# A change to a kernel

A Trainium2 kernel in raw Bass. Each change is traced through the code before it is run; then its result is given, and at the end why.

## The inputs

From the reference program:

~~~python
D_MODEL = 1024
BATCH = 1
SEQ = 512
DEPTH = 1
HEAD_DIM = 64
N_HEADS_TOTAL = D_MODEL // HEAD_DIM
A_HEADS = N_HEADS_TOTAL // 4
B_HEADS = 3 * N_HEADS_TOTAL // 8
C_HEADS = N_HEADS_TOTAL - A_HEADS - B_HEADS
C_KV_HEADS = 2
C_GROUP = C_HEADS // C_KV_HEADS
A_QK_DIM = HEAD_DIM // 2
A_V_DIM = HEAD_DIM
MOBA_BLOCK = 256
MOBA_TOPK = 3
MOBA_QCHUNK = 32
WINDOW = 128
DENSE_QBLOCK = 128
ALIBI_MAX = 8.0
A_Q_W = A_HEADS * 2 * A_QK_DIM
A_K_W = A_HEADS * 2 * A_QK_DIM
A_V_W = A_HEADS * A_V_DIM
B_W = B_HEADS * HEAD_DIM
C_Q_W = C_HEADS * HEAD_DIM
C_KV_W = C_KV_HEADS * HEAD_DIM
IN_WIDTH = A_Q_W + A_K_W + A_V_W + 3 * B_W + C_Q_W + 2 * C_KV_W
MIX_WIDTH = A_V_W + B_W + C_Q_W
PEER_HEADS = 8
PEER_NKEYS = 128
PEER_N = PEER_NKEYS * PEER_NKEYS
PEER_TOPK = 16
PEER_QDIM = 256
PEER_CHUNK = 128
N_MOD = 6
EPS = 1e-6
kernel_name = "hymba_diff_moba_swa_peer_adaln"
_drawn_inputs = setup_inputs
def setup_inputs(seed: int = 0) -> dict:
    key = jax.random.key(seed)
    ks = jax.random.split(key, 20)
    f32 = jnp.float32
    D = D_MODEL
    def nrm(k, shape, scale):
        return jax.random.normal(k, shape, f32) * scale
    return {
        "x": nrm(ks[0], (BATCH, SEQ, D), 1.0),
        "c": nrm(ks[1], (BATCH, D), 1.0),
        "norm1_g": 1.0 + nrm(ks[2], (DEPTH, D), 0.02),
        "norm2_g": 1.0 + nrm(ks[3], (DEPTH, D), 0.02),
        "w_ada": nrm(ks[4], (DEPTH, D, N_MOD * D), 0.5 * D ** -0.5),
        "b_ada": nrm(ks[5], (DEPTH, N_MOD * D), 0.02),
        "w_in": nrm(ks[6], (DEPTH, D, IN_WIDTH), D ** -0.5),
        "w_out": nrm(ks[7], (DEPTH, MIX_WIDTH, D), MIX_WIDTH ** -0.5),
        "lam_q1": nrm(ks[8], (DEPTH, A_QK_DIM), 0.1),
        "lam_k1": nrm(ks[9], (DEPTH, A_QK_DIM), 0.1),
        "lam_q2": nrm(ks[10], (DEPTH, A_QK_DIM), 0.1),
        "lam_k2": nrm(ks[11], (DEPTH, A_QK_DIM), 0.1),
        "subln_g": 1.0 + nrm(ks[12], (DEPTH, A_V_DIM), 0.02),
        "sinks": nrm(ks[13], (DEPTH, C_HEADS), 0.5),
        "peer_wq": nrm(ks[14], (DEPTH, D, PEER_HEADS * PEER_QDIM), D ** -0.5),
        "peer_keys": nrm(ks[15], (DEPTH, PEER_HEADS, 2, PEER_NKEYS, PEER_QDIM // 2), (PEER_QDIM // 2) ** -0.5),
        "peer_u": nrm(ks[16], (DEPTH, PEER_N, D), D ** -0.5),
        "peer_v": nrm(ks[17], (DEPTH, PEER_N, D), (PEER_HEADS * PEER_TOPK) ** -0.5),
        "final_g": 1.0 + nrm(ks[18], (D,), 0.02),
    }
def setup_inputs(seed=0):
    import zlib
    import numpy as np
    out = dict(_drawn_inputs(seed))
    spreads = {}
    factors = {'norm1_g': 8.0,
     'norm2_g': 8.0,
     'b_ada': 3.997,
     'lam_q1': 64.0,
     'lam_k1': 64.0,
     'lam_q2': 6.187,
     'lam_k2': 8.0,
     'subln_g': 8.0,
     'sinks': 64.0,
     'peer_wq': 3.691,
     'peer_keys': 3.719,
     'peer_u': 4.102,
     'peer_v': 3.717,
     'final_g': 8.142}
    for name, (base, spread) in spreads.items():
        noise = np.random.default_rng([zlib.crc32(name.encode()), seed]).standard_normal(out[name].shape)
        drawn = base * np.exp(spread * noise) if base else spread * noise
        out[name] = __import__('jax').numpy.asarray(drawn.astype(out[name].dtype))
    for name, factor in factors.items():
        out[name] = (out[name] * factor).astype(out[name].dtype)
    return out
~~~

## The kernel

This version passes the check below. Parts that the changes do not touch are left out, as marked.

~~~python
import numpy as np
import concourse.bass as bass
from concourse import mybir
from contextlib import ExitStack
P = 128
D, S = 1024, 512
KD = D // P
NT = S // P
HD = 64
NA, NB, NCH = 4, 6, 6
CG = NCH // 2
NHEADS = NA + NB + NCH
# ... lines 13 to 16 left out
GT = 1
DT = S - GT * P
GB = 32
# ... lines 20 to 47 left out
Q_TILES = [0, 1, 4, 5, 6, 10, 11, 12]
# ... lines 49 to 76 left out
def peer_block_kernel(nc, x, c_col, norm1_col, w_ada, b_ada, w_in, w_out, lam_vecs, subln_row, sinks_row,
# ... lines 78 to 81 left out
    with ctx:
# ... lines 83 to 88 left out
        def at(name, kib, shape, dt=f32):
            return nc.alloc_sbuf_tensor_at(name, shape, dt, offset=base + int(kib * 1024))
        x_sb = at("x_sb", 0, [P, NT, D])
        square = at("square", 16, [P, NT, D])
        h1_hi = at("h1_hi", 16, [P, KD, S], f32r)
        h1 = at("h1", 32, [P, KD, S])
        h1_lo = at("h1_lo", 32, [P, KD, S], f32r)
# ... lines 96 to 99 left out
        oT_lo = [at(f"oT_lo{j}", kib, [P, KD // 2, P], f32r) for j, kib in enumerate((188, 198))]
        Sb = at("Sb", 84, [P, 6, S])
# ... lines 102 to 104 left out
        qkT = at("qkT", 112, [P, QK_TILES, S])
# ... lines 106 to 109 left out
        g2_row = at("g2_row", 172, [P, D])
        mod_acc = at("mod_acc", 176, [P, 2, 512])
        sh_acc = at("sh_acc", 184, [P, D])
        o_tile = [at(f"o_tile{i}", kib, [P, D]) for i, kib in enumerate((140, 144, 180, 184))]
        o_sq = at("o_sq", 188, [P, NA * HD])
# ... lines 115 to 121 stand in the diff
        oT_last = at("oT_last", 180, [P, KD, P], f32r)
        oT_last_lo = at("oT_last_lo", 140, [P, KD, P], f32r)
        h2 = at("h2", 16, [P, NT, D])
        hT = at("hT", 24, [P, KD, P])
        keys = at("keys", 140, [P, 2 * PH, NKEYS])
# ... lines 127 to 134 stand in the diff
        topp = at("topp", 194, [P, NT, PH, TOPK], u32)
        side_u = at("side_u", 104, [P, 2, NT * PH * TOPK], u32)
        eidx = at("eidx", 197, [P, PH * TOPK], u32)
        gate = at("gate", 198, [P, NT, PH * TOPK])
        onehot = at("onehot", 48, [P, TOPK, PH * TOPK], bf16)
        iota_a = at("iota_a", 52, [P, TOPK, PH * TOPK], bf16)
# ... lines 141 to 153 stand in the diff
        hot_j = at("hot_j", 128, [P, 2, 4, P])
        hot_i = at("hot_i", 132, [P, 2, 4, P])
        w_hi = [at(f"w_hi{j}", kib, [P, 2, DT], f32r) for j, kib in enumerate((128, 194))]
        w_lo = [at(f"w_lo{j}", kib, [P, 2, DT], f32r) for j, kib in enumerate((176, 179))]
        rows = [at(f"row{j}", k, [P, D]) for j, k in enumerate((84, 104, 108, 136, 160, 168,
# ... lines 159 to 161 left out
        w_hi_end = at("w_hi_end", 156, [P, TAIL, DT], f32r)
        w_lo_end = at("w_lo_end", 132, [P, TAIL, DT], f32r)
# ... lines 164 to 166 left out
        dist = sb("dist", [P, S])
# ... lines 168 to 201 left out
        wgt = sb("wgt", [P, 4])
# ... lines 203 to 223 left out
        s_wohi, s_wolo, s_othi = sem("w_out_hi_ready"), sem("w_out_lo_ready"), sem("o_hi_ready")
# ... lines 225 to 229 left out
        s_dv = sem("vector_steps")
# ... lines 231 to 242 left out
        s_hhi, s_hT = sem("h_hi_ready"), sem("hT_ready")
        s_u, s_v = [sem("u_loaded0"), sem("u_loaded1")], [sem(f"v_loaded{j}") for j in range(4)]
        s_uhi, s_ulo, s_vhi, s_vlo = sem("u_hi_ready"), sem("u_lo_ready"), sem("v_hi_ready"), sem("v_lo_ready")
# ... lines 246 to 251 left out
        s_x2, s_f2, s_fm, s_fs, s_res = (sem(n) for n in ("x2_ready", "x2_squares", "x2_mean", "x2_std", "result_ready"))
        gates = nc.dram_tensor("gates", [DT // GB, P, NCHUNK, GB], f32).ap()
        spill = nc.dram_tensor("spill", [SPILL, P, DT], f32).ap()
        y_bank = [[bank["S0"], bank["S1"]], [bank["S2"], bank["T0"]], [bank["T1"], bank["G"]]]
        def at_end(m):
            return isinstance(m, int) and m >= NCHUNK - TAIL
        def after(eng, s, n):
            if isinstance(n, int) and n < 1:
# ... lines 260 to 266 stand in the diff
            return pair.rearrange("p i (b t) -> p i b t", t=GB)
        def weight_pair(w, w_end, i, c):
            if at_end(i):
# ... lines 270 to 272 left out
        def within(i, last=NCHUNK - 1):
# ... lines 274 to 315 left out
        def done(eng, ins, s):
            tally[s.name] = tally.get(s.name, 0) + 1
            ins.then_inc(s, 1)
            eng.wait_ge(s, tally[s.name])
# ... lines 320 to 338 left out
        SUB_NORM_AT = [LAST[7] + n for n in (6, 10, 16, 17)]
        H2_SLOT = [0, 1, 1, 3]
# ... lines 341 to 348 stand in the diff
            if e < 4:
                eng.wait_ge(s_qfront, e - 1)
# ... lines 351 to 355 left out
        for J, (i, j) in enumerate(JOBS):
            for qt, kk, _, _ in plan[j][1]:
                for n in (TILES.index(qt), TILES.index(kk)):
                    if n not in known:
                        NEEDS[J] = NEEDS.get(J, []) + [n]
                        known.add(n)
            v = {"C": 3, "A": 7, "B": 12}[plan[j][0]]
            if v not in known:
                VALUES[J] = [v]
                known.add(v)
        block = ctx.enter_context(nc.Block())
        @block.tensor
        def _(pe):
# ... lines 369 to 401 left out
            def columns(s, acc):
# ... lines 403 to 411 left out
            columns(1, sh_acc).then_inc(full["G"], 1)
# ... lines 413 to 416 left out
            def first_two():
                banks = [bank["G"], bank["S0"]]
                for j in range(KD + 2):
                    for n in range(2):
# ... lines 421 to 429 left out
                        if 0 <= k < KD:
                            pe.wait_ge(s_h1hi, k + 1)
                            kk = slice(k * P, k * P + P)
# ... lines 433 to 444 left out
            def project(n, part):
# ... lines 446 to 450 left out
                for k in range(2 * part, 2 * part + 2):
                    kk = slice(k * P, k * P + P)
# ... lines 453 to 457 left out
            def project_v(n, part):
# ... lines 459 to 466 left out
                hi = w_in_hi[:, pair, :].rearrange("p a (k c) -> p a k c", k=KD)
                lo = w_in_lo[:, pair, :].rearrange("p a (k c) -> p a k c", k=KD)
# ... lines 469 to 510 left out
            def pv(J):
# ... lines 512 to 522 left out
                place = HD + n * HD if ahead else n * HD
# ... lines 524 to 589 left out
            for J in range(-2, N + 1):
# ... lines 591 to 634 left out
                if J == N - 2:
                    for b, tiles in EARLY_O:
                        o_columns_last(b, tiles)
# ... lines 638 to 652 left out
            def key_scores(e):
# ... lines 654 to 658 left out
                    if e % 4 == 3:
                        mm.then_inc(full[kb[i]], 1)
# ... lines 661 to 675 stand in the diff
                    emptied(("h2T", i, half))
            for e in range(2):
                take(f"S{e}", ("q", e))
                q_passes(e, slice(0, NT - 1)).then_inc(s_qfront, 1)
            for half in range(2):
                h2_columns(NT - 1, half, f"T{(N + 1 + half) % 2}")
            for e in range(2):
                b = f"S{e}"
                for k in range(KD):
                    pe.wait_ge(s_hT, k // 4 + 1)
                    mm = pe.matmul(bank[b][:, (NT - 1) * P:S], wq_raw[:, e, k * P:k * P + P], hT[:, k, :],
# ... lines 687 to 692 left out
            for e in range(2, 2 * PH):
                b = f"S{e % 3}"
                take(b, ("q", e))
                q_passes(e, slice(0, NT)).then_inc(full[b], 1)
                key_scores(e - 1)
            key_scores(2 * PH - 1)
            def a_chunk(i, c, part=range(KD)):
# ... lines 700 to 702 left out
                ps = bank[f"S{c % 2}" if early else f"O{c % 2}"]
                if part[0] == 0:
                    after(pe, s_gelu, i - 1)
                    pe.wait_ge(s_uhi, i + 1)
                    pe.wait_ge(s_ulo, i + 1)
# ... lines 708 to 716 stand in the diff
                a_chunk(i, i)
            for tile in range(NT - GT):
# ... lines 719 to 722 left out
                for n, m in enumerate((key_f[:, tile + GT, 0, :], key_f[:, tile + GT, 1, :], gate[:, tile + GT, :])):
# ... lines 724 to 730 left out
                for tb in range(4 * tile, 4 * tile + 4):
                    for b in range(GB // 4):
                        B = tb * (GB // 4) + b
# ... lines 734 to 742 left out
                for i in BETWEEN[tile + 1][:-1] if tile < NT - GT - 1 else BETWEEN[NT - GT]:
                    a_chunk(i, i)
            a_chunk(EARLY, 0)
            emptied(("cols", NT - GT - 1))
            pe.wait_ge(s_gt, DT // 4)
            pe.wait_ge(s_gelu, EARLY)
            def v_chunk(i, c):
# ... lines 750 to 753 left out
                for t in range(NT - GT):
                    tt = slice(t * P, t * P + P)
# ... lines 756 to 823 left out
        def _(sp):
# ... lines 825 to 843 left out
            for n, (s, first, last) in enumerate(ADA_PIECES):
                if n == 2:
                    sp.dma_start(x_sb[:, :, :], x[0].rearrange("(t p) d -> p t d", p=P)).then_inc(s_x, 16)
# ... lines 847 to 875 left out
            def load_w_out(k, s):
                sp.dma_start(w_outs[k][:, :], w_out[k * P:k * P + P, :]).then_inc(s, 16)
# ... lines 878 to 881 left out
            sp.dma_start(x_sb[:, :, :], x[0].rearrange("(t p) d -> p t d", p=P)).then_inc(s_x, 16)
# ... lines 883 to 950 left out
            for n in range(NT + 1):
# ... lines 952 to 954 left out
                sp.dma_start(out[0, i * P:i * P + P, part], x_sb[:, i, part]).then_inc(s_out, 16)
            sp.wait_ge(s_out, 16 * (NT + 1))
        @block.gpsimd
        def _(pool):
# ... lines 959 to 972 left out
            pool.affine_select(out=dist[:, :], in_=dist[:, :], compare_op=ALU.is_ge, fill=FAR, base=S - P,
                               pattern=[[-1, S]], channel_multiplier=1).then_inc(s_const, 1)
# ... lines 975 to 989 left out
            for i in range(NT):
                pool.wait_ge(s_ms, 2 + i)
                r = slice(NT + i, NT + i + 1)
                pool.tensor_tensor(rstd[:, r], ss[:, r], power[:, 0:1], ALU.pow).then_inc(s_std, 1)
            def wq_low(e):
                pool.wait_ge(s_qhi, e + 1)
                wq_place_free(pool, e)
                pool.tensor_tensor(wq_lo[e % 2][:, :], wq_raw[:, e % 4, :], wq_hi_of(e)[:, :].bitcast(f32),
# ... lines 998 to 1002 left out
            def split_u(i, c):
                if not within(i):
                    return
# ... lines 1006 to 1012 stand in the diff
                    return
                place = place_of(n, c)
# ... lines 1015 to 1019 left out
                pool.tensor_copy(stage[:, place:place + 1], eidx[:, bass.ds(n, 1)]).then_inc(s_stg, 1)
                pool.wait_ge(s_stg, n + 1)
                pool.sem_inc(s_clear, 1)
                for table, slot in ((peer_u, 2 * place), (peer_v, 2 * place + 1)):
                    pool.indirect_dma_start(rows[slot][:, :], None, table[:, :],
                                            bass.IndirectOffsetOnAxis(stage[:, place:place + 1], 0))\
# ... lines 1026 to 1039 left out
        def _(act):
# ... lines 1041 to 1051 left out
            for i in range(NT):
                act.activation(square[:, i, :], x_sb[:, i, :], ACT.Square, accum_out=ss[:, i:i + 1]).then_inc(s_ss, 1)
# ... lines 1054 to 1056 left out
            for i in range(NT):
                act.activation(x_sb[:, i, :], x_sb[:, i, :], ACT.Identity, scale=rstd[:, i:i + 1]).then_inc(s_xn, 1)
            def win_high(n):
# ... lines 1060 to 1062 left out
                act.activation(w_in_hi[:, n % 3, :], w_raw[:, n % 3, :], ACT.Copy).then_inc(s_inhi, 1)
# ... lines 1064 to 1108 left out
            def take_pT(J):
# ... lines 1110 to 1113 left out
                act.activation(pT[:, J % 2, 0:n], ps[:, 0:n], ACT.Copy).then_inc(freeing(("pT", J)), 1)
            def take_oT(i):
                if i >= 1:
                    taken(act, ("y", i - 1, 1))
                for half in range(2):
                    ps = taken(act, ("oT", i, half))
                    act.activation(oT[:, 4 * half:4 * half + 4, :], ps[:, :].rearrange("p (a b) -> p a b", b=P),
                                   ACT.Copy).then_inc(s_othi, 1)
            def take_oT_first(tiles):
                key = ("oT_first", tiles[0])
                ps = taken(act, key)
                act.activation(oT[:, tiles[0]:tiles[-1] + 1, :],
                               ps[:, 0:len(tiles) * P].rearrange("p (a b) -> p a b", b=P), ACT.Copy)\
                   .then_inc(s_othi, 1)
            def take_oT_last(b, tiles):
                ps = taken(act, ("oT_last", b))
                act.activation(oT_last[:, tiles[0]:tiles[-1] + 1, :],
                               ps[:, 0:len(tiles) * P].rearrange("p (a b) -> p a b", b=P), ACT.Copy)\
                   .then_inc(s_othi, 1)
            def out_high(k):
# ... lines 1134 to 1137 left out
                    act.wait_ge(s_wout, 16 * 5)
                    unit_done(act, 19)
# ... lines 1140 to 1152 stand in the diff
                act.wait_ge(s_wq[e % 4], 16 * (e // 4 + 1))
                act.activation(wq_hi_of(e)[:, :], wq_raw[:, e % 4, :], ACT.Copy).then_inc(s_qhi, 1)
            for J in range(-1, N):
# ... lines 1156 to 1180 left out
                if J == TILE_END[0] + 3:
                    for tiles in AB_TILES:
                        take_oT_first(tiles)
# ... lines 1184 to 1204 left out
            def take_scores(g, i):
# ... lines 1206 to 1209 left out
                act.activation(sc[:, n % 8, :], ps[:, :], ACT.Copy).then_inc(freeing(("sc", g, i)), 1)
            def u_high(i, c):
# ... lines 1212 to 1215 left out
                act.activation(u_hi[c % 2][:, :], u_raw[:, c % 2, :], ACT.Copy).then_inc(s_uhi, 1)
            for e in range(2 * PH):
# ... lines 1218 to 1224 left out
                act.activation(qT[:, e % 3, :], ps[:, :], ACT.Copy).then_inc(freeing(("q", e)), 1)
# ... lines 1226 to 1243 left out
            def w_high(i, c):
# ... lines 1245 to 1251 left out
                act.activation(weight_pair(w_hi, w_hi_end, i, c), gate_pair(c), ACT.Copy).then_inc(s_whi, 1)
            def gelu(i, slot, c):
# ... lines 1254 to 1257 left out
                act.activation(a_act[:, bass.ds(slot, 1), :].rearrange("p o t -> p (o t)"),
                               bank[f"S{c % 2}" if early else f"O{c % 2}"][:, 0:DT], ACT.Gelu).then_inc(s_gelu, 1)
# ... lines 1260 to 1282 left out
            for tile in range(NT - GT):
                for tb in range(4 * tile, 4 * tile + 4):
                    i = beside(tb)
                    after(act, s_gst[tb % 2], 16 * (tb // 2))
                    for b in range(GB // 4):
                        act.wait_ge(s_gm, tb * (GB // 4) + b + 1)
# ... lines 1289 to 1294 left out
                    act.wait_ge(s_gt, (tb + 1) * (GB // 4))
# ... lines 1296 to 1324 left out
            def squares(i, half=None):
                part = slice(0, D) if half is None else slice(512 * half, 512 * half + 512)
                to = ss[:, 2 * NT + i:2 * NT + i + 1] if half is None else half_ss[:, 2 * i + half:2 * i + half + 1]
                act.activation(rows[2][:, part], x_sb[:, i, part], ACT.Square, accum_out=to).then_inc(s_f2, 1)
# ... lines 1329 to 1332 left out
            def parts_and_tile(m, c, late, numbers):
                parts(m, c, late, numbers)
                if isinstance(m, int) and m == NCHUNK - AHEAD - 4:
                    act.wait_ge(s_x2, 1)
# ... lines 1337 to 1340 left out
            for i in range(GT, NT):
                for half in range(2):
                    act.wait_ge(s_x2, 2 * i + half)
# ... lines 1344 to 1347 left out
        def _(dve):
            def bcast(ap, shape):
                return ap.to_broadcast(shape)
            for _, maps, scale, slope, _, _, _, _ in plan:
                half = slice(maps[0][2], maps[0][2] + HD)
                place = Q_TILES.index(maps[0][0])
# ... lines 1354 to 1358 left out
            dve.tensor_tensor(c_silu[:, :], c_in[:, :], c_tmp[:, :], ALU.mult).then_inc(s_silu, 1)
# ... lines 1360 to 1379 left out
            def mod_row(n):
# ... lines 1381 to 1389 left out
                ins.then_inc(freeing(("row", n)), 1)
# ... lines 1391 to 1414 left out
            dve.tensor_scalar(ss[:, 0:NT], ss[:, 0:NT], 1.0 / D, EPS, ALU.mult, ALU.add).then_inc(s_ms, 1)
# ... lines 1416 to 1427 left out
            dve.scalar_tensor_tensor(out=a1_col[:, :], in0=m_cols[:, 0:KD], scalar=1.0, in1=n1_col[:, :],
                                     op0=ALU.add, op1=ALU.mult).then_inc(freeing("mod_cols"), 1)
            win_low(2)
            emptied(dve, "mod_cols")
            for k in range(KD):
                ps = bank[turn[("xT", k)][0]]
                dve.wait_ge(s_h1hi, k + 1)
                if k % 2 == 0:
                    dve.tensor_scalar(h1[:, k, :], ps[:, :], a1_col[:, k:k + 1], sh1_col[:, k:k + 1],
                                      ALU.mult, ALU.add).then_inc(freeing(("xT", k)), 1)
# ... lines 1438 to 1442 left out
            dve.tensor_reduce(lam_s[:, 0:2], lam_prod[:, :, :], AX, ALU.add).then_inc(s_lp, 1)
# ... lines 1444 to 1475 left out
            def combine(J):
# ... lines 1477 to 1487 left out
                dve.scalar_tensor_tensor(out=one, in0=two, scalar=r, in1=one,
                                         op0=ALU.mult, op1=ALU.add).then_inc(s_comb, 1)
# ... lines 1490 to 1495 left out
            def group_out(g):
# ... lines 1497 to 1502 left out
                if kind == "C":
                    dve.wait_ge(s_es, i + 1)
                    done(dve, dve.tensor_tensor(sums, sums, esink[:, i * NCH:i * NCH + NCH], ALU.add), s_dv)
# ... lines 1506 to 1509 left out
                dve.tensor_tensor(o, ps[:, HD:HD + nh * HD].rearrange("p (h d) -> p h d", d=HD),
                                  r.unsqueeze(2).to_broadcast([P, nh, HD]), ALU.mult).then_inc(freeing(("o", g)), 1)
                if kind == "A":
                    emptied(dve, ("o", g))
                    sq = o_sq[:, :].rearrange("p (h d) -> p h d", d=HD)
                    done(dve, dve.tensor_tensor(sq, o, o, ALU.mult), s_dv)
                    done(dve, dve.tensor_reduce(sso[:, i * NA:i * NA + NA], sq, AX, ALU.add), s_dv)
            def sub_norm(i):
                o = o_tile[i][:, 0:NA * HD].rearrange("p (h d) -> p h d", d=HD)
                done(dve, dve.tensor_tensor(o, o, sso[:, i * NA:i * NA + NA].unsqueeze(2).to_broadcast([P, NA, HD]),
                                            ALU.mult), s_dv)
                done(dve, dve.tensor_tensor(o, o, subln[:, :].unsqueeze(1).to_broadcast([P, NA, HD]), ALU.mult), s_dv)
            def add_mixer(i, half):
                if i == 0:
                    dve.wait_ge(s_x, 32)
                at = slice(512 * half, 512 * half + 512)
                ps = taken(dve, ("y", i, half))
                dve.tensor_tensor(mod_acc[:, half, :], ps[:, :], g1_row[:, at], ALU.mult)\
                   .then_inc(freeing(("y", i, half)), 1)
                emptied(dve, ("y", i, half))
                ins = dve.tensor_tensor(x_sb[:, i, at], x_sb[:, i, at], mod_acc[:, half, :], ALU.add)
                done(dve, ins, s_x1 if half else s_dv)
            def norm_in(i):
                r = slice(NT + i, NT + i + 1)
                done(dve, dve.tensor_tensor_reduce(out=flat, in0=x_sb[:, i, :], in1=x_sb[:, i, :], scale=1.0,
                                                   scalar=0.0, op0=ALU.mult, op1=ALU.add, accum_out=ss[:, r]), s_dv)
                dve.tensor_scalar(ss[:, r], ss[:, r], 1.0 / D, EPS, ALU.mult, ALU.add).then_inc(s_ms, 1)
            def norm_out(i):
                r = slice(NT + i, NT + i + 1)
                dve.wait_ge(s_std, 2 + i)
                done(dve, dve.scalar_tensor_tensor(out=h2[:, H2_SLOT[i], :], in0=x_sb[:, i, :], scalar=rstd[:, r],
                                                   in1=a2_row[:, :], op0=ALU.mult, op1=ALU.mult), s_dv)
                own = h2[:, H2_SLOT[i], :]
                dve.tensor_tensor(own, own, sh2_row[:, :], ALU.add).then_inc(s_h2, 1)
# ... lines 1544 to 1557 stand in the diff
                dve.wait_ge(s_othi, O_KEYS.index(key) + 1)
                dve.tensor_tensor(lo, ps[:, 0:lo.shape[1] * P].rearrange("p (a b) -> p a b", b=P), hi.bitcast(f32),
                                  ALU.subtract).then_inc(freeing(key), 1)
            def o_low_last(b, tiles):
                part = slice(tiles[0], tiles[-1] + 1)
                o_low(("oT_last", b), oT_last[:, part, :], oT_last_lo[:, part, :])
            def wq_low(e, J):
                dve.wait_ge(s_qhi, e + 1)
                taken(dve, ("pT", J))
                dve.tensor_tensor(wq_lo[e][:, :], wq_raw[:, e, :], wq_hi_of(e)[:, :].bitcast(f32), ALU.subtract)\
                   .then_inc(s_qlo, 1)
            for J in range(-2, N):
# ... lines 1570 to 1587 left out
                if J == N - 1:
                    for b, tiles in EARLY_O:
                        o_low_last(b, tiles)
# ... lines 1591 to 1598 left out
                if J == LAST[7] + 2:
                    dve.tensor_scalar(sso[:, :], sso[:, :], 1.0 / HD, EPS, ALU.mult, ALU.add).then_inc(s_sso, 1)
# ... lines 1601 to 1682 left out
            def decode_all():
# ... lines 1684 to 1688 left out
                place, other = mod_acc[:, 0, :], mod_acc[:, 1, :]
# ... lines 1690 to 1693 left out
                done(dve, dve.tensor_copy(place, pos), s_dv)
                split_u(FIRST_LOW)
                done(dve, dve.tensor_scalar(one, one, -1.0, 0.0, ALU.add, ALU.max), s_dv)
                done(dve, dve.scalar_tensor_tensor(out=one, in0=two, scalar=-6.0, in1=one, op0=ALU.add, op1=ALU.max),
                     s_dv)
                done(dve, dve.scalar_tensor_tensor(out=one, in0=place, scalar=-48.0, in1=one, op0=ALU.add,
                                                   op1=ALU.max), s_dv)
                done(dve, dve.tensor_scalar(two, one, 8.0, 8.0, ALU.mult, ALU.add), s_dv)
                done(dve, dve.tensor_scalar(other, one, 4.0, 24.0, ALU.mult, ALU.add), s_dv)
                split_u(FIRST_LOW + 1)
                done(dve, dve.scalar_tensor_tensor(out=two, in0=one, scalar=16.0, in1=two, op0=ALU.mult, op1=ALU.min),
                     s_dv)
                done(dve, dve.scalar_tensor_tensor(out=other, in0=one, scalar=48.0, in1=other, op0=ALU.add,
# ... lines 1707 to 1711 left out
                done(dve, dve.tensor_tensor(side16[:, 1, :, :, :].rearrange("p t k h -> p t h k"),
                                            place.rearrange("p (t h k) -> p t h k", t=NT, h=PH),
                                            two.rearrange("p (t h k) -> p t h k", t=NT, h=PH), ALU.subtract), s_dv)
                dve.wait_ge(s_si, NT)
            def normalise():
                every = gate[:, :, :].rearrange("p t (h k) -> p (t h) k", k=TOPK)
                dve.wait_ge(s_ge, 1)
                done(dve, dve.tensor_reduce(gsum[:, :], every, AX, ALU.add), s_dv)
                done(dve, dve.reciprocal(gsum[:, :], gsum[:, :]), s_dv)
                done(dve, dve.tensor_tensor(every, every, gsum[:, :].unsqueeze(2).to_broadcast([P, NT * PH, TOPK]),
                                            ALU.mult), s_idx)
            def split_u(i):
                if i == FIRST_LOW:
# ... lines 1725 to 1731 stand in the diff
                    done(dve, dve.tensor_tensor(onehot[:, :, :], side16[:, s, i, :, :].rearrange("p k h -> p (k h)")
                                                .unsqueeze(1).to_broadcast([P, TOPK, HK]), iota_a[:, :, :],
# ... lines 1734 to 1737 left out
                    done(dve, dve.tensor_tensor(hot, hot, si16[:, i, s, :, :].unsqueeze(2)
                                                .to_broadcast([P, TOPK, TOPK, PH]), ALU.mult), s_dv)
                    for n in chunks[s][1]:
                        split_u(n)
                    for half in (8, 4, 2):
                        done(dve, dve.tensor_tensor(onehot[:, 0:half, :], onehot[:, 0:half, :],
                                                    onehot[:, half:2 * half, :], ALU.add), s_dv)
                    hot = onehot[:, :, :].rearrange("p a (k h) -> p a k h", h=PH)
                    ins = dve.tensor_tensor(key_f[:, i, s, :].rearrange("p (h k) -> p k h", h=PH), hot[:, 0, :, :],
                                            hot[:, 1, :, :], ALU.add)
                    done(dve, ins, s_dv if s == 0 or i < GT else ready)
                    for n in chunks[s][2]:
                        split_u(n)
                if i < GT:
                    done(dve, dve.scalar_tensor_tensor(out=eidx[:, :], in0=key_f[:, i, 0, :], scalar=float(NKEYS),
                                                       in1=key_f[:, i, 1, :], op0=ALU.mult, op1=ALU.add), ready)
            decode_all()
            for tile in range(NT - GT):
                if tile == 0:
                    first, last = FIRST_LOW + 3, BETWEEN[0].stop
                    decode(GT, s_dv, [([first], [], [first + 1]), ([], [first + 2], [])])
                    normalise()
                    rest = list(range(first + 3, last))
                else:
                    rest = list(BETWEEN[tile])[1:]
                    decode(tile + GT, s_idx, [([], rest[0:1], rest[1:2]), ([], rest[2:3], rest[3:4])])
                    rest = rest[4:]
                if tile == NT - GT - 1:
# ... lines 1766 to 1773 left out
                for B in range(tile * P // 4, (tile + 1) * P // 4):
                    after(dve, s_gm, B - 1)
                    for tok in range(4):
                        n = 4 * B + tok
                        dve.tensor_scalar(hot_i[:, B % 2, tok, :], iota_k[:, :], cols[:, 0, n:n + 1],
                                          cols[:, 2, n:n + 1], ALU.is_equal, ALU.mult)
                    dve.tensor_tensor(hot_j[:, B % 2, :, :], iota_k[:, :].unsqueeze(1).to_broadcast([P, 4, P]),
                                      cols[:, 1, 4 * B:4 * B + 4].unsqueeze(2).to_broadcast([P, 4, P]),
                                      ALU.is_equal).then_inc(s_hot, 1)
                    if B % 4 == 3:
# ... lines 1784 to 1790 stand in the diff
                    return
                late = isinstance(i, int) and i >= MAIN
                dve.wait_ge(s_g[c // 4 % 2], 16 * (over(i, c, 8) + 1))
# ... lines 1794 to 1798 left out
                dve.tensor_tensor(gate_pair(c), by_block(a_act[:, slot:slot + 2, :]), gate_pair(c), ALU.mult)\
# ... lines 1800 to 1806 left out
            def row_sum(n, c):
                q = slice(c % 4, c % 4 + 1)
                dve.wait_ge(s_wgt, n + 1)
# ... lines 1810 to 1816 stand in the diff
                hi, lo = (v_hi_end, v_lo_end) if end else (v_hi, v_lo)
                q = i % TAIL if end else c % 2
                dve.wait_ge(s_vhi, i + 1)
                if end:
                    dve.wait_ge(s_a, NCHUNK)
                dve.tensor_tensor(lo[:, q, :], v_raw[c % 4][:, :], hi[:, q, :].bitcast(f32), ALU.subtract)\
                   .then_inc(s_vlo, 1)
            def chunk(i, c, late, numbers):
# ... lines 1825 to 1831 left out
                for n, g in numbers:
                    after(dve, s_dot, n)
                    place = place_of(n, g)
                    dve.wait_ge(s_got[2 * place], 16 * (over(n, g, RING) + 1))
                    dve.scalar_tensor_tensor(out=rows[2 * place][:, :], in0=rows[2 * place][:, :], scalar=1.0,
                                             in1=h2[:, 0, :],
                                             op0=ALU.mult, op1=ALU.mult, accum_out=dots[:, g % 4:g % 4 + 1])\
# ... lines 1839 to 1841 left out
                for n, g in sums:
                    row_sum(n, g)
# ... lines 1844 to 1850 stand in the diff
                r = slice(2 * NT + i, 2 * NT + i + 1)
                if i < GT:
                    dve.wait_ge(s_f2, 1)
                    dve.tensor_scalar(ss[:, r], ss[:, r], 1.0 / D, EPS, ALU.mult, ALU.add).then_inc(s_fm, 1)
                    return
                dve.wait_ge(s_f2, 1 + 2 * i)
                done(dve, dve.tensor_tensor(ss[:, r], half_ss[:, 2 * i:2 * i + 1], half_ss[:, 2 * i + 1:2 * i + 2],
                                            ALU.add), s_dv)
                dve.tensor_scalar(ss[:, r], ss[:, r], 1.0 / D, EPS, ALU.mult, ALU.add).then_inc(s_fm, 1)
            def last_norm(i):
                r = slice(2 * NT + i, 2 * NT + i + 1)
# ... lines 1862 to 1864 left out
                for part in (slice(0, 512), slice(512, D)) if i == NT - 1 else (slice(0, D),):
                    dve.scalar_tensor_tensor(out=x_sb[:, i, part], in0=x_sb[:, i, part], scalar=rstd[:, r],
                                             in1=fin_row[:, part], op0=ALU.mult, op1=ALU.mult).then_inc(s_res, 1)
            def chunk_and_tile(m, c, late, numbers):
                chunk(m, c, late, numbers)
                if not isinstance(m, int):
# ... lines 1871 to 1879 stand in the diff
                    last_norm(0)
            dve.wait_ge(s_gst[0], 16 * (BLOCKS // 2))
# ... lines 1882 to 1885 left out
            def last_half(i, half):
                part = slice(512 * half, 512 * half + 512)
                dve.wait_ge(s_yt, 2 * (i - GT) + half + 1)
                done(dve, dve.tensor_tensor(last_y[half], y_bank[i - GT][half][:, :], g2_row[:, part],
                                            ALU.mult), s_dv)
                ins = dve.tensor_tensor(x_sb[:, i, part], x_sb[:, i, part], last_y[half], ALU.add)
                ins.then_inc(s_x2, 1)
            last_half(GT, 0)
            last_half(GT, 1)
            for i in range(GT, NT):
# ... lines 1896 to 1931 left out
~~~

## The check

Each version is built for the chip and then run in the instruction-level simulator with its race detector on. The run must end, and the outputs must be finite and agree with the reference within bounds. A version can fail by a data race, a semaphore race, a deadlock, NaN or inf, wrong values, a read of memory that it has not written, or a refusal by the build. The simulator fills memory that was never written with NaN and refuses most reads of bytes that still belong to an earlier tile. The race detector takes semaphore waits and drains, with what follows from them, as order. Queue order serves between TensorE's matmuls and transposes, except in the row-tile case below; on another engine it does not order a compute instruction's write after an earlier compute instruction's read, whatever the distance. It also counts as data races, when nothing orders them, two engines on one PSUM bank and 32-partition quadrant, reads included; two matmuls from different row tiles of one tiling mode into one bank and quadrant; and two Pool instructions in which different Q7 cores both read or both write the same 16 partitions, the cores being counted from each operand's start partition. A wait on an engine's compute instruction covers its earlier compute instructions. Most reads of SBUF or PSUM bytes last written under another tensor's name are refused, padding included.

## Change 1, to the kernel above

~~~diff
--- before.py
+++ after.py
@@ -115,7 +115,7 @@
         pT = at("pT", 190, [P, 2, S])
         b_half = at("b_half", 194, [P, 3, 512])
         w_outs = [at(f"w_outs{k}", kib, [P, D]) for k, kib in enumerate((48, 52, 56, 60, 112, 116, 132, 136))]
-        wo_hi = [at(f"wo_hi{k}", kib, [P, D], f32r) for k, kib in enumerate((24, 28, 44, 76))]
+        wo_hi = [at(f"wo_hi{k}", kib, [P, D], f32r) for k, kib in enumerate((24, 28))]
         wo_hi_c = [at(f"wo_hi{k}", kib, [P, D], f32r) for k, kib in ((5, 194), (6, 104), (7, 108))]
         wo_lo = [at(f"wo_lo{k}", kib, [P, D], f32r) for k, kib in enumerate((48, 52, 56, 60, 112, 116, 132, 136))]
         v_r = at("v_r", 156, [P, NT, V_COLS], f32r)
@@ -127,8 +127,8 @@
         wq_raw = at("wq_raw", 96, [P, 4, D])
         wq_hi = [at(f"wq_hi{j}", kib, [P, D], f32r) for j, kib in enumerate((88, 80))]
         wq_lo = [at(f"wq_lo{j}", kib, [P, D], f32r) for j, kib in enumerate((92, 84))]
-        h_hi = at("h_hi", 32, [P, S // GB, KD, GB], f32r)
-        h_lo = at("h_lo", 64, [P, S // GB, KD, GB], f32r)
+        h_hi = at("h_hi", 32, [P, KD, S], f32r)
+        h_lo = at("h_lo", 64, [P, KD, S], f32r)
         sc = at("sc", 112, [P, 8, S])
         qT = at("qT", 128, [P, 3, S])
         si = at("si", 190, [P, NT, PH, 2, TOPK], u32)
@@ -141,13 +141,13 @@
         si16 = at("si16", 156, [P, NT, 2, TOPK, PH], bf16)
         side16 = at("side16", 158, [P, 2, NT, TOPK, PH], bf16)
         a_act = at("a_act", 20, [P, AHEAD, DT])
-        y0 = at("y0", 32, [P, D])
+        y0 = at("y0", 32, [P, KD, S])[:, :, 0:P]
         g_in = [at(f"g_in{j}", kib, [P, DT // GB, 4, GB]) for j, kib in enumerate((56, 182))]
         cols = at("cols", 56, [P, 3, DT])
         v_raw = [at(f"v_raw{j}", kib, [P, D]) for j, kib in enumerate((48, 52, 164, 190))]
         u_raw = at("u_raw", 96, [P, 2, D])
         u_hi = [at(f"u_hi{j}", kib, [P, D], f32r) for j, kib in enumerate((88, 80))]
-        u_lo = [at(f"u_lo{j}", kib, [P, D], f32r) for j, kib in enumerate((92, 64))]
+        u_lo = [at("u_lo0", 92, [P, KD, P], f32r)[:, :, :], h_lo[:, :, 0:P]]
         v_hi = at("v_hi", 112, [P, 2, D], f32r)
         v_lo = at("v_lo", 120, [P, 2, D], f32r)
         g_out = [at("g_out0", 112, [P, P, GB]), at("g_out1", 140, [P, P, GB])]
@@ -260,7 +260,9 @@
                 return
             eng.wait_ge(s, n)
         def half_columns(h, i, half):
-            return h[:, i * P // GB:i * P // GB + P // GB, 4 * half:4 * half + 4, :].rearrange("p n a t -> p a n t")
+            return h[:, 4 * half:4 * half + 4, i * P:i * P + P]
+        def by_k(row):
+            return row.rearrange("p (k c) -> p k c", k=KD)
         def gate_pair(c):
             return g_in[c // 4 % 2][:, :, c % 4:c % 4 + 2, :].rearrange("p b i t -> p i b t")
         def by_block(pair):
@@ -341,8 +343,14 @@
         def out_hi(k, half=None):
             if k == 4:
                 return v_r[:, :, 192:448] if half is None else v_r[:, 2 * half:2 * half + 2, 192:448]
+            if k in (2, 3):
+                last = (h_hi, h_lo)[k - 2][:, :, (NT - 1) * P:S]
+                return last if half is None else last[:, 4 * half:4 * half + 4, :]
             t = wo_hi[k] if k < 4 else wo_hi_c[k - 5]
             return t[:, :] if half is None else t[:, half * 512:half * 512 + 512]
+        def in_pieces(k, whole):
+            pieces = {2: KD, 3: KD, 4: NT}
+            return whole.rearrange("p (t c) -> p t c", t=pieces[k]) if k in pieces else whole
         def wq_hi_of(e):
             return wq_hi[e % 2]
         def wq_place_free(eng, e):
@@ -661,15 +669,15 @@
                 if e % 4 != 3:
                     mm.then_inc(s_qTu, 1)
             def q_passes(e, tiles):
-                blocks = slice(tiles.start * P // GB, tiles.stop * P // GB)
+                columns = slice(tiles.start * P, tiles.stop * P)
                 ps = bank[f"S{e % 3}"][:, tiles.start * P:tiles.stop * P]
                 pe.wait_ge(s_qhi, e + 1)
                 pe.wait_ge(s_qlo, e + 1)
                 for k in range(KD):
                     kk = slice(k * P, k * P + P)
-                    pe.matmul(ps, wq_hi_of(e)[:, kk], h_hi[:, blocks, k, :], start=(k == 0), stop=False)
-                    pe.matmul(ps, wq_hi_of(e)[:, kk], h_lo[:, blocks, k, :], start=False, stop=False)
-                    mm = pe.matmul(ps, wq_lo[e % 2][:, kk], h_hi[:, blocks, k, :], start=False, stop=(k == KD - 1))
+                    pe.matmul(ps, wq_hi_of(e)[:, kk], h_hi[:, k, columns], start=(k == 0), stop=False)
+                    pe.matmul(ps, wq_hi_of(e)[:, kk], h_lo[:, k, columns], start=False, stop=False)
+                    mm = pe.matmul(ps, wq_lo[e % 2][:, kk], h_hi[:, k, columns], start=False, stop=(k == KD - 1))
                 return mm
             for i in range(NT - 1):
                 for half in range(2):
@@ -708,9 +716,9 @@
                 q = c % 2
                 for k in part:
                     kk = slice(k * P, k * P + P)
-                    pe.matmul(ps[:, 0:DT], u_hi[q][:, kk], h_hi[:, GT * P // GB:S // GB, k, :], start=(k == 0), stop=False)
-                    pe.matmul(ps[:, 0:DT], u_hi[q][:, kk], h_lo[:, GT * P // GB:S // GB, k, :], start=False, stop=False)
-                    mm = pe.matmul(ps[:, 0:DT], u_lo[q][:, kk], h_hi[:, GT * P // GB:S // GB, k, :], start=False, stop=(k == KD - 1))
+                    pe.matmul(ps[:, 0:DT], u_hi[q][:, kk], h_hi[:, k, GT * P:S], start=(k == 0), stop=False)
+                    pe.matmul(ps[:, 0:DT], u_hi[q][:, kk], h_lo[:, k, GT * P:S], start=False, stop=False)
+                    mm = pe.matmul(ps[:, 0:DT], u_lo[q][:, k, :], h_hi[:, k, GT * P:S], start=False, stop=(k == KD - 1))
                 if part[-1] == KD - 1:
                     mm.then_inc(s_a, 1)
             for i in BETWEEN[0][:-1]:
@@ -1006,7 +1014,7 @@
                 if i == 1:
                     taken(pool, ("q", 2 * PH - 1))
                 pool.wait_ge(s_uhi, i + 1)
-                pool.tensor_tensor(u_lo[c % 2][:, :], u_raw[:, c % 2, :], u_hi[c % 2][:, :].bitcast(f32),
+                pool.tensor_tensor(u_lo[c % 2], by_k(u_raw[:, c % 2, :]), by_k(u_hi[c % 2][:, :]).bitcast(f32),
                                    ALU.subtract).then_inc(s_ulo, 1)
             def gather(n, c):
                 if not within(n):
@@ -1140,13 +1148,12 @@
                 if k == 4:
                     taken(act, ("o", 2 * NT - 1))
                 raw = w_outs[k][:, :]
-                act.activation(out_hi(k), raw.rearrange("p (t c) -> p t c", t=NT) if k == 4 else raw, ACT.Copy)\
-                   .then_inc(s_wohi, 1)
+                act.activation(out_hi(k), in_pieces(k, raw), ACT.Copy).then_inc(s_wohi, 1)
             def take_h2T(i, half):
                 ps = taken(act, ("h2T", i, half))[:, :].rearrange("p (a b) -> p a b", b=P)
                 if i == NT - 1:
                     act.activation(hT[:, 4 * half:4 * half + 4, :], ps, ACT.Copy).then_inc(s_hT, 1)
-                act.activation(half_columns(h_hi, i, half), ps.rearrange("p a (n t) -> p a n t", t=GB), ACT.Copy)                   .then_inc(s_hhi, 1)
+                act.activation(half_columns(h_hi, i, half), ps, ACT.Copy).then_inc(s_hhi, 1)
             def wq_high(e):
                 if e >= 2:
                     wq_place_free(act, e)
@@ -1544,14 +1551,12 @@
             def h_low(i, half):
                 ps = taken(dve, ("h2T", i, half))
                 dve.wait_ge(s_hhi, 2 * i + half + 1)
-                dve.tensor_tensor(half_columns(h_lo, i, half), ps[:, :].rearrange("p (a n t) -> p a n t", a=4, t=GB),
+                dve.tensor_tensor(half_columns(h_lo, i, half), ps[:, :].rearrange("p (a b) -> p a b", b=P),
                                   half_columns(h_hi, i, half).bitcast(f32), ALU.subtract)\
                    .then_inc(freeing(("h2T", i, half)), 1)
             def out_low(k):
                 dve.wait_ge(s_wohi, OUT_ORDER.index(k) + 1)
-                raw, lo, hi = w_outs[k][:, :], wo_lo[k][:, :], out_hi(k)
-                if k == 4:
-                    raw, lo = (a.rearrange("p (t c) -> p t c", t=NT) for a in (raw, lo))
+                raw, lo, hi = in_pieces(k, w_outs[k][:, :]), in_pieces(k, wo_lo[k][:, :]), out_hi(k)
                 dve.tensor_tensor(lo, raw, hi.bitcast(f32), ALU.subtract).then_inc(s_wolo, 1)
             def o_low(key, hi, lo):
                 ps = taken(dve, key)
@@ -1725,7 +1730,7 @@
                     dve.wait_ge(s_ulo, i)
                 if i >= FIRST_LOW:
                     dve.wait_ge(s_uhi, i + 1)
-                    dve.tensor_tensor(u_lo[i % 2][:, :], u_raw[:, i % 2, :], u_hi[i % 2][:, :].bitcast(f32),
+                    dve.tensor_tensor(u_lo[i % 2], by_k(u_raw[:, i % 2, :]), by_k(u_hi[i % 2][:, :]).bitcast(f32),
                                       ALU.subtract).then_inc(s_ulo, 1)
             def decode(i, ready, chunks):
                 for s in range(2):
@@ -1784,7 +1789,7 @@
                         split_u(BETWEEN[tile].stop + B // 4 - 8 * tile + 1)
             for i in list(BETWEEN[3][1:]) + [EARLY]:
                 split_u(i)
-            done(dve, dve.memset(y0[:, :], 0.0), s_dv)
+            done(dve, dve.memset(y0, 0.0), s_dv)
             dve.wait_ge(s_gm, DT // 4)
             def product(i, c):
                 if not within(i):
@@ -1810,7 +1815,7 @@
                 after(dve, s_acc, n)
                 place = place_of(n, c)
                 dve.wait_ge(s_got[2 * place + 1], 16 * (over(n, c, RING) + 1))
-                dve.scalar_tensor_tensor(out=y0[:, :], in0=rows[2 * place + 1][:, :], scalar=wgt[:, q], in1=y0[:, :],
+                dve.scalar_tensor_tensor(out=y0, in0=by_k(rows[2 * place + 1][:, :]), scalar=wgt[:, q], in1=y0,
                                          op0=ALU.mult, op1=ALU.add).then_inc(s_acc, 1)
             def split_v(i, c):
                 end = at_end(i)
@@ -1844,7 +1849,7 @@
                 if not late and within(i + NEXT):
                     q = (c + 1) % 2
                     dve.wait_ge(s_uhi, i + NEXT + 1)
-                    dve.tensor_tensor(u_lo[q][:, :], u_raw[:, q, :], u_hi[q][:, :].bitcast(f32),
+                    dve.tensor_tensor(u_lo[q], by_k(u_raw[:, q, :]), by_k(u_hi[q][:, :]).bitcast(f32),
                                       ALU.subtract).then_inc(s_ulo, 1)
             last_y = rows[1][:, 0:512], rows[1][:, 512:1024]
             def mean_squares(i):
@@ -1871,9 +1876,9 @@
                     return
                 if m == NCHUNK - 2 * AHEAD + 1:
                     dve.wait_ge(s_acc, PH * TOPK)
-                    done(dve, dve.tensor_tensor(y0[:, :], y0[:, :], g2_row[:, :], ALU.mult), s_dv)
+                    done(dve, dve.tensor_tensor(y0, y0, by_k(g2_row[:, :]), ALU.mult), s_dv)
                 if m == NCHUNK - 2 * AHEAD + 2:
-                    dve.tensor_tensor(x_sb[:, 0, :], x_sb[:, 0, :], y0[:, :], ALU.add).then_inc(s_x2, 1)
+                    dve.tensor_tensor(by_k(x_sb[:, 0, :]), by_k(x_sb[:, 0, :]), y0, ALU.add).then_inc(s_x2, 1)
                 if m == NCHUNK - AHEAD - 2:
                     mean_squares(0)
                 if m == NCHUNK - AHEAD:
~~~

### Trace

1. The hunks, in order.
 - `wo_hi` loses its entries at 44 and 76 KiB and keeps 24 and 28.
 - `h_hi` (32 KiB) and `h_lo` (64 KiB) change from `[P, 16, KD, 32]` to `[P, KD, S]`, still 16 KiB each.
 - `y0` becomes a view `[:, :, 0:P]` of `[P, KD, S]` at 32. `u_lo[0]` becomes `[P, KD, P]` at 92, and `u_lo[1]` becomes `h_lo[:, :, 0:P]`.
 - `half_columns` is rewritten and `by_k` is added.
 - `out_hi(2)` and `out_hi(3)` return the last tile's columns of `h_hi` and `h_lo`. `in_pieces` is added.
 - `q_passes` and `a_chunk` index `[:, k, columns]`; the `u_lo` operand is `[:, k, :]`.
 - The Pool `split_u`, `out_high`, `take_h2T`, `h_low`, `out_low`, the DVE `split_u`, the `y0` memset, `row_sum`, `chunk` and `chunk_and_tile` take the new views.
 - No semaphore, wait or bank changes.

2. Bytes of the new layout. Element (k, t) of `h_hi` lies at 32 KiB + 2048k + 4t. Tile 0 is 512 bytes at the start of each 2 KiB row, and tile 3 is the 512 bytes from 1536. At k=7 tile 3 ends at 32 KiB + 14336 + 2048 = 48 KiB, and `h_lo` ends at 80 KiB. The outer extents are unchanged, so no space sum is needed.

3. Writers and readers of `h_hi`. `half_columns(h_hi, i, half)` gives `[P, 4, 128]`: k = 4·half to 4·half+3, t = 128i to 128i+127. ACT's `ps` is `[P, 4, 128]` from "p (a b) -> p a b", so the shapes agree. At i=0 half 0 it writes k 0..3, t 0..127; at i=2 half 1, k 4..7, t 256..383; at i=3 half 1, k 4..7, t 384..511. `h_low` uses the same pieces after `s_hhi` reaches 2i+half+1. `q_passes(e, slice(0, 3))` reads t 0..383 into `ps` columns 0..383; with `slice(0, 4)` it reads all 512. `a_chunk` reads t 128..511 into `ps[:, 0:DT]`, and DT is 384. Token order is the same as the former blocks 4..15 gave. The local name `columns` hides the function `columns(s, acc)` only inside `q_passes`, which does not call it.

4. `out_hi(2)` in shape. `in_pieces(2, raw)` makes `[P, 8, 128]` from 1024, equal to `h_hi[:, :, 384:512]`. Column d of `w_out` goes to (d // 128, d % 128). A half is k = 4·half..4·half+3, which is d = 512·half..512·half+511, matching `wo_lo[k]` stored flat. `out_low` writes `wo_lo[2]` through the same split, in place over `w_outs[2]`, element for element. PE lines that take `out_hi(k, half)` are left out; for k=4 they already receive a three-dimensional `[P, 2, 256]`, and the old `q_passes` fed a `[P, 16, 32]` moving operand into a flat bank, so `[P, 4, 128]` is of a kind already built.

5. Does the wider spread of `out_hi(2)` hit bytes that were free only in part? It formerly took 44..48, which is k 6 and 7 of `h1_lo` (32..48). It now touches every k of `h1_lo`. `project(n, part)` goes over k = 2·part and 2·part+1, so k 6 and 7 are a unit's last reads and k 0..5 come earlier on PE. IN_WIDTH is 2560, giving 20 units, and `out_high` contains `unit_done(act, 19)`, the last unit. Its guarding `if` is left out, but `wo_hi[0]` at 24 overlies `h1_hi`, which the last unit also reads. A wait on PE's increment covers the earlier matmuls, and the Trainium skill states that matmuls complete in program order. The extra rows are covered whenever the old ones were.

6. The same for `out_hi(3)`, formerly 76..80 and now in strips over 64..80. The placements of `w_raw`, `w_in_hi` and `w_in_lo` are left out. Any input weight staged there is consumed by a unit up to 19, and the wait for unit 19 covers all of them, along with the writes that PE had waited for. An unseen tenant with some other lifetime cannot be excluded from the printed lines, but 64..76 had to be free for `h_lo` tiles 0..2, and those are written after the first mixer tiles.

7. Overlap while the output weights live: ACT writes `h_hi` tiles 0..2 while later `y` matmuls still read `out_hi(2)`. Those are t 0..383 against 384..511 of each row, disjoint in bytes. Tile 3 is written by `take_h2T(3, half)` after `taken(act, ("h2T", 3, half))`. The transposes depend on `h2` of tile 3, hence on `add_mixer(3, ·)`, hence on the last `y` matmuls. `h_low(3, ·)` takes the same PSUM key and then `s_hhi`. Closed, and the readers see the bytes under the names `h_hi` and `h_lo` that wrote them.

8. `u_lo[1]` in tile 0 of `h_lo`: first written by Pool at i=1, after `taken(pool, ("q", 2 * PH - 1))`, that is, after the last `q_passes`. From then on `h_lo` is read only by `a_chunk`, at t ≥ 128, disjoint from t 0..127. PE reads `u_lo[1][:, k, :]`, at byte 2048k, written by `by_k` from columns 128k..128k+127, which equals the former `[:, kk]`. Reuse two chunks later keeps the same `s_uhi` waits. `u_lo0` at 92 is written under its own name before any read.

9. `y0`: the memset follows the gate matmuls known through `after(dve, s_gm, B - 1)`, and those stand behind all `q_passes` on PE. Its bytes are t 0..127 of each `h_hi` row; the concurrent `a_chunk` reads start at t=128. All reads of `y0` stay within the memset part, so the other name `h_hi` is never read through `y0`. `row_sum`, the `g2_row` product and the `x_sb` addition are all `[P, 8, 128]` with d = 128k + c, in SBUF, fp32. The per-partition scalar `wgt[:, q]` is unaffected.

10. Could a tail buffer contiguous over 36..48 now strike `y0`? The places of `v_hi_end` and `v_lo_end` are left out. `split_v` waits `s_a` ≥ NCHUNK for the low one, so `h_*` and `u_lo` reads have ended. The last `y0` read is the addition at m = NCHUNK − 2·AHEAD + 2, which increments `s_x2`. ACT waits `s_x2` ≥ 1 at NCHUNK − AHEAD − 4, and DVE waits `s_f2` at NCHUNK − AHEAD − 2 in `mean_squares(0)`, which follows ACT's squares of that sum. Tail chunks come after those on both engines if TAIL is small beside AHEAD. DVE therefore holds a wait covering its own earlier read. ACT's exact line for the high part is unseen.

11. Operand legality. Partitions stay in dim 0; the later steps of the `h_hi`, `h_lo` and `y0` views are 512 and 1 elements, and those of `u_lo0` and the `by_k` views are 128 and 1, inside each tensor's row. All addresses are multiples of 4. The Trainium skill requires just that of SBUF operands. `bitcast(f32)` keeps the element size. Pool's operands all start at partition 0, so each core keeps its own 16 partitions.

12. Weighing: the change is a consistent relabelling of the columns, with the three borrowers (`wo_hi` 2 and 3, `u_lo[1]`, `y0`) moved along with their tiles. The riskiest new access is `out_high(2)` and `out_high(3)` spreading over whole 16 KiB ranges, closed by `unit_done(act, 19)`; next is a tail buffer over `y0`, closed by the `s_x2` and `s_f2` waits. No failure was reached, and the remaining doubt is in unseen placements. The forecast is a pass.

Verdict before the run: it passes the check (chance of passing: 87 in 100).

### Result

The version passed the check. It also gave the right result on a Trainium2 chip.

## Why change 1 passed

A near version failed with a data race:

~~~text
RaceCondition: Single-core race (core 0)
WRITE(u_lo1_139) without proper synchronization with prior op READ(h_lo_114) which is PE instruction #1782, but this WRITE is only synchronized with PE instructions through #1772.
Prior Instruction I-2531 :  PE Matmult out=[dt.float32@bank_S0_set:[[512, 128], [1, 384]]] in=[dt.float32r@h_lo_114_set+128:[[4096, 128], [1, 384]], dt.float32r@u_hi0_136_set:[[1024, 128], [1, 128]]] start_tensor_calc=False stop_tensor_calc=False tile_size=(128, 128) tile_position=(0, 0) 
[cut]
~~~

From that version to this one:

~~~diff
--- before.py
+++ after.py
@@ -142,5 +142,5 @@
         side16 = at("side16", 158, [P, 2, NT, TOPK, PH], bf16)
         a_act = at("a_act", 20, [P, AHEAD, DT])
-        y0 = at("y0", 32, [P, D])
+        y0 = at("y0", 32, [P, KD, S])[:, :, 0:P]
         g_in = [at(f"g_in{j}", kib, [P, DT // GB, 4, GB]) for j, kib in enumerate((56, 182))]
         cols = at("cols", 56, [P, 3, DT])
@@ -148,5 +148,5 @@
         u_raw = at("u_raw", 96, [P, 2, D])
         u_hi = [at(f"u_hi{j}", kib, [P, D], f32r) for j, kib in enumerate((88, 80))]
-        u_lo = [at(f"u_lo{j}", kib, [P, D], f32r) for j, kib in enumerate((92, 64))]
+        u_lo = [at("u_lo0", 92, [P, KD, P], f32r)[:, :, :], h_lo[:, :, 0:P]]
         v_hi = at("v_hi", 112, [P, 2, D], f32r)
         v_lo = at("v_lo", 120, [P, 2, D], f32r)
@@ -262,4 +262,6 @@
         def half_columns(h, i, half):
             return h[:, 4 * half:4 * half + 4, i * P:i * P + P]
+        def by_k(row):
+            return row.rearrange("p (k c) -> p k c", k=KD)
         def gate_pair(c):
             return g_in[c // 4 % 2][:, :, c % 4:c % 4 + 2, :].rearrange("p b i t -> p i b t")
@@ -717,5 +719,5 @@
                     pe.matmul(ps[:, 0:DT], u_hi[q][:, kk], h_hi[:, k, GT * P:S], start=(k == 0), stop=False)
                     pe.matmul(ps[:, 0:DT], u_hi[q][:, kk], h_lo[:, k, GT * P:S], start=False, stop=False)
-                    mm = pe.matmul(ps[:, 0:DT], u_lo[q][:, kk], h_hi[:, k, GT * P:S], start=False, stop=(k == KD - 1))
+                    mm = pe.matmul(ps[:, 0:DT], u_lo[q][:, k, :], h_hi[:, k, GT * P:S], start=False, stop=(k == KD - 1))
                 if part[-1] == KD - 1:
                     mm.then_inc(s_a, 1)
@@ -1013,5 +1015,5 @@
                     taken(pool, ("q", 2 * PH - 1))
                 pool.wait_ge(s_uhi, i + 1)
-                pool.tensor_tensor(u_lo[c % 2][:, :], u_raw[:, c % 2, :], u_hi[c % 2][:, :].bitcast(f32),
+                pool.tensor_tensor(u_lo[c % 2], by_k(u_raw[:, c % 2, :]), by_k(u_hi[c % 2][:, :]).bitcast(f32),
                                    ALU.subtract).then_inc(s_ulo, 1)
             def gather(n, c):
@@ -1729,5 +1731,5 @@
                 if i >= FIRST_LOW:
                     dve.wait_ge(s_uhi, i + 1)
-                    dve.tensor_tensor(u_lo[i % 2][:, :], u_raw[:, i % 2, :], u_hi[i % 2][:, :].bitcast(f32),
+                    dve.tensor_tensor(u_lo[i % 2], by_k(u_raw[:, i % 2, :]), by_k(u_hi[i % 2][:, :]).bitcast(f32),
                                       ALU.subtract).then_inc(s_ulo, 1)
             def decode(i, ready, chunks):
@@ -1788,5 +1790,5 @@
             for i in list(BETWEEN[3][1:]) + [EARLY]:
                 split_u(i)
-            done(dve, dve.memset(y0[:, :], 0.0), s_dv)
+            done(dve, dve.memset(y0, 0.0), s_dv)
             dve.wait_ge(s_gm, DT // 4)
             def product(i, c):
@@ -1814,5 +1816,5 @@
                 place = place_of(n, c)
                 dve.wait_ge(s_got[2 * place + 1], 16 * (over(n, c, RING) + 1))
-                dve.scalar_tensor_tensor(out=y0[:, :], in0=rows[2 * place + 1][:, :], scalar=wgt[:, q], in1=y0[:, :],
+                dve.scalar_tensor_tensor(out=y0, in0=by_k(rows[2 * place + 1][:, :]), scalar=wgt[:, q], in1=y0,
                                          op0=ALU.mult, op1=ALU.add).then_inc(s_acc, 1)
             def split_v(i, c):
@@ -1848,5 +1850,5 @@
                     q = (c + 1) % 2
                     dve.wait_ge(s_uhi, i + NEXT + 1)
-                    dve.tensor_tensor(u_lo[q][:, :], u_raw[:, q, :], u_hi[q][:, :].bitcast(f32),
+                    dve.tensor_tensor(u_lo[q], by_k(u_raw[:, q, :]), by_k(u_hi[q][:, :]).bitcast(f32),
                                       ALU.subtract).then_inc(s_ulo, 1)
             last_y = rows[1][:, 0:512], rows[1][:, 512:1024]
@@ -1875,7 +1877,7 @@
                 if m == NCHUNK - 2 * AHEAD + 1:
                     dve.wait_ge(s_acc, PH * TOPK)
-                    done(dve, dve.tensor_tensor(y0[:, :], y0[:, :], g2_row[:, :], ALU.mult), s_dv)
+                    done(dve, dve.tensor_tensor(y0, y0, by_k(g2_row[:, :]), ALU.mult), s_dv)
                 if m == NCHUNK - 2 * AHEAD + 2:
-                    dve.tensor_tensor(x_sb[:, 0, :], x_sb[:, 0, :], y0[:, :], ALU.add).then_inc(s_x2, 1)
+                    dve.tensor_tensor(by_k(x_sb[:, 0, :]), by_k(x_sb[:, 0, :]), y0, ALU.add).then_inc(s_x2, 1)
                 if m == NCHUNK - AHEAD - 2:
                     mean_squares(0)
~~~

The easiest place to break was the memory lent out under `h_hi` and `h_lo` once columns were laid `[P, KD, S]`. In that layout tile 0, the part `a_chunk` never reads, is no longer one contiguous 4 KiB block: it is the first 512 bytes of each 2 KiB row.

The near version had the new layout but kept `u_lo[1]` as a flat `[P, D]` at 64 KiB. Its 4096 bytes cover rows k=0 and k=1 of `h_lo` whole, tokens 128..511 included. The message names exactly that: a write of `u_lo1_139` against a PE read of `h_lo_114_set+128`, `[1, 384]`, which is the k=0 operand `h_lo[:, k, GT * P:S]`. The write was ordered with PE only through #1772, the read is #1782.

The line that keeps this version right is `h_lo[:, :, 0:P]` as `u_lo[1]`: tokens 0..127 of every row, disjoint from `GT * P:S`. Pool's `taken(pool, ("q", 2 * PH - 1))` covers the earlier `q_passes` reads of those columns. The flat `y0` at 32 would have lain over `h_hi` rows 0 and 1 in the same way; `[:, :, 0:P]` avoids it.

The trace in hindsight. The forecast was right. Step 8 decided it: `u_lo[1]` at t 0..127 is "disjoint" from the `a_chunk` reads at t ≥ 128, with the `("q", 2 * PH - 1)` wait for the earlier ones; step 9 does the same for `y0`. Step 12 ranked `out_high(2)` and `out_high(3)` as riskiest, while the near version's run broke at `u_lo[1]`. Steps 4, 5, 6 and 10 rested on left-out lines: the PE users of `out_hi`, the condition before `unit_done(act, 19)`, the tenants of 64..80 KiB and the places of `v_hi_end` and `v_lo_end`. The pass settles those doubts for the simulator; the correct chip result agrees.

To carry over. When a buffer's axes are reordered, recompute in bytes which part is idle and check that every tensor placed by address over that part follows the new strides, since a flat borrower then overlaps live columns.
